# Expert biases packed into one three-quadrant tile, with the bias matmuls of the MoE loop regrouped and issued ahead

A Trainium2 kernel in raw Bass, reviewed for correctness before it was run.

## The reference

~~~python
import jax, jax.numpy as jnp
from jax import lax
import numpy as np
D_MODEL = 1024
BATCH = 1
SEQ = 256
DEPTH = 1
D_MIX = D_MODEL
HEAD_DIM = 64
G_WIDTH = D_MIX // 4
R_WIDTH = 3 * D_MIX // 8
M_WIDTH = D_MIX - G_WIDTH - R_WIDTH
G_HEADS = G_WIDTH // HEAD_DIM
R_HEADS = R_WIDTH // HEAD_DIM
M_HEADS = M_WIDTH // HEAD_DIM
CHUNK = 128
W_LORA = 64
A_LORA = 64
G_LORA = 128
CONV_K = 3
G_PROJ = 2 * G_WIDTH
R_PROJ = 3 * R_WIDTH + W_LORA + A_LORA + G_LORA
M_PROJ = 4 * M_WIDTH + 4 * M_HEADS
P_IN = G_PROJ + R_PROJ + M_PROJ
N_EXPERTS = 32
TOP_K = 4
D_FF = D_MODEL
SWIGLU_LIMIT = 7.0
SWIGLU_ALPHA = 1.702
MOE_BLOCK = 256
LN_EPS = 1e-5
RWKV_GN_EPS = 64e-5
DEEPNORM_ALPHA = (2 * DEPTH) ** 0.25
DEEPNORM_BETA = (8 * DEPTH) ** -0.25
kernel_name = 'hybrid_gmlp_rwkv7_mlstm_moe_encoder'
def _head_norm(t, eps):
    t = t.astype(jnp.float32)
    mu = jnp.mean(t, -1, keepdims=True)
    var = jnp.mean(jnp.square(t - mu), -1, keepdims=True)
    return (t - mu) * lax.rsqrt(var + eps)
def _layer_norm(x, g, b):
    return (_head_norm(x, LN_EPS) * g + b).astype(x.dtype)
def _bidir(t):
    return jnp.stack([t, jnp.flip(t, axis=1)])
def _flip_bwd(t):
    return jnp.stack([t[0], jnp.flip(t[1], axis=1)])
def _merge_dirs(t):
    return t[0] + jnp.flip(t[1], axis=1)
def _centred_dwconv(x, w, b):
    r = w.shape[0] // 2
    sn = x.shape[1]
    xp = jnp.pad(x, ((0, 0), (r, r), (0, 0)))
    y = b
    for j in range(w.shape[0]):
        y = y + xp[:, j:j + sn] * w[j]
    return y
def gmlp_mixer(p, ln_g, ln_b, ws, bs):
    bn, sn, _ = p.shape
    p = jax.nn.gelu(p.astype(jnp.float32), approximate=False)
    u, v = p[..., :G_WIDTH], p[..., G_WIDTH:]
    v = _head_norm(v, LN_EPS) * ln_g + ln_b
    vc = v.reshape(bn, sn // CHUNK, CHUNK, G_HEADS, HEAD_DIM)
    y = jnp.einsum('hpq,bcqhe->bcphe', ws, vc) + jnp.transpose(bs)[None, None, :, :, None]
    return u * y.reshape(bn, sn, G_WIDTH)
def _wkv7_step(state, inp):
    r, w, k, v, a, b = inp
    sa = jnp.einsum('phvk,phk->phv', state, a)
    state = state * w[:, :, None, :] + sa[..., None] * b[:, :, None, :] + v[..., None] * k[:, :, None, :]
    return state, jnp.einsum('phvk,phk->phv', state, r)
def rwkv7_mixer(p, mu, w0, w2, a0, a2, g2, k_k, k_a, r_k, ln_g, ln_b):
    bn, sn, _ = p.shape
    pf = p.astype(jnp.float32)
    p_prev = jnp.pad(pf, ((0, 0), (1, 0), (0, 0)))[:, :-1]
    p_next = jnp.pad(pf, ((0, 0), (0, 1), (0, 0)))[:, 1:]
    pf = pf + mu[0] * (p_prev - pf) + mu[1] * (p_next - pf)
    o3 = 3 * R_WIDTH
    r, k, v, wd, ad, gd = jnp.split(pf, [R_WIDTH, 2 * R_WIDTH, o3, o3 + W_LORA, o3 + W_LORA + A_LORA], axis=-1)
    w_log = -jax.nn.softplus(-(w0[:, None, None] + jnp.einsum('bsr,drc->dbsc', jnp.tanh(wd), w2))) - 0.5
    decay = jnp.exp(-jnp.exp(w_log))
    iclr = jax.nn.sigmoid(a0[:, None, None] + jnp.einsum('bsr,drc->dbsc', ad, a2))
    gate = jax.nn.sigmoid(gd) @ g2
    hs = lambda t: t.reshape(t.shape[:-1] + (R_HEADS, HEAD_DIM))
    kk = hs(k * k_k)
    kk = kk / jnp.maximum(jnp.sqrt(jnp.sum(kk * kk, -1, keepdims=True)), 1e-12)
    k_dir = hs(k * (1.0 + (iclr - 1.0) * k_a))
    r_h, v_h = hs(r), hs(v)
    kk2 = _bidir(kk)
    tm = lambda t: jnp.moveaxis(t, 2, 0).reshape(sn, 2 * bn, R_HEADS, HEAD_DIM)
    xs = (tm(_bidir(r_h)), tm(_flip_bwd(hs(decay))), tm(_flip_bwd(k_dir)), tm(_bidir(v_h)),
          tm(-kk2), tm(kk2 * _flip_bwd(hs(iclr))))
    state0 = jnp.zeros((2 * bn, R_HEADS, HEAD_DIM, HEAD_DIM), jnp.float32)
    _, out = lax.scan(_wkv7_step, state0, xs)
    out = _merge_dirs(jnp.moveaxis(out.reshape(sn, 2, bn, R_HEADS, HEAD_DIM), 0, 2))
    out = _head_norm(out, RWKV_GN_EPS).reshape(bn, sn, R_WIDTH) * ln_g + ln_b
    bonus = jnp.sum(jnp.sum(r_h * k_dir * r_k, -1, keepdims=True), 0) * v_h
    return (out + bonus.reshape(bn, sn, R_WIDTH)) * gate
def mlstm_mixer(p, conv_w, conv_b, gate_b, ln_g):
    bn, sn, _ = p.shape
    nc = sn // CHUNK
    pf = p.astype(jnp.float32)
    qk, v, o, gates = jnp.split(pf, [2 * M_WIDTH, 3 * M_WIDTH, 4 * M_WIDTH], axis=-1)
    qk = jax.nn.silu(_centred_dwconv(qk, conv_w, conv_b))
    hs = lambda t: t.reshape(t.shape[:-1] + (M_HEADS, HEAD_DIM))
    q = hs(qk[..., :M_WIDTH])
    k = hs(qk[..., M_WIDTH:]) * HEAD_DIM ** -0.5
    v = hs(v)
    gates = (gates + gate_b).reshape(bn, sn, 2, 2, M_HEADS)
    ig = _flip_bwd(jnp.moveaxis(gates[:, :, 0], 2, 0))
    lf = _flip_bwd(jnp.moveaxis(jax.nn.log_sigmoid(gates[:, :, 1]), 2, 0))
    ch = lambda t: t.reshape(2 * bn, nc, CHUNK, M_HEADS, HEAD_DIM).transpose(1, 0, 3, 2, 4)
    chg = lambda t: t.reshape(2 * bn, nc, CHUNK, M_HEADS).transpose(1, 0, 3, 2)
    xs = (ch(_bidir(q)), ch(_bidir(k)), ch(_bidir(v)), chg(ig), chg(lf))
    tril = jnp.tril(jnp.ones((CHUNK, CHUNK), dtype=bool))
    def chunk_step(carry, inp):
        c_st, n_st, m_st = carry
        qc, kc, vc, igc, lfc = inp
        bcum = jnp.cumsum(lfc, axis=-1)
        dmat = jnp.where(tril, bcum[..., :, None] - bcum[..., None, :] + igc[..., None, :], -jnp.inf)
        inter = bcum + m_st[..., None]
        m_t = jnp.maximum(jnp.max(dmat, -1), inter)
        sc = jnp.einsum('phtd,phsd->phts', qc, kc) * jnp.exp(dmat - m_t[..., None])
        w_inter = jnp.exp(inter - m_t)
        num = jnp.einsum('phts,phsd->phtd', sc, vc) + w_inter[..., None] * jnp.einsum('phtd,phde->phte', qc, c_st)
        den = jnp.sum(sc, -1) + w_inter * jnp.einsum('phtd,phd->pht', qc, n_st)
        h = num / jnp.maximum(jnp.abs(den), jnp.exp(-m_t))[..., None]
        b_last = bcum[..., -1]
        lw = b_last[..., None] - bcum + igc
        m_new = jnp.maximum(b_last + m_st, jnp.max(lw, -1))
        wts = jnp.exp(lw - m_new[..., None])
        dec = jnp.exp(b_last + m_st - m_new)
        c_st = dec[..., None, None] * c_st + jnp.einsum('phs,phsd,phse->phde', wts, kc, vc)
        n_st = dec[..., None] * n_st + jnp.einsum('phs,phsd->phd', wts, kc)
        return (c_st, n_st, m_new), h
    carry0 = (jnp.zeros((2 * bn, M_HEADS, HEAD_DIM, HEAD_DIM), jnp.float32),
              jnp.zeros((2 * bn, M_HEADS, HEAD_DIM), jnp.float32),
              jnp.zeros((2 * bn, M_HEADS), jnp.float32))
    _, hseq = lax.scan(chunk_step, carry0, xs)
    hseq = hseq.transpose(1, 0, 3, 2, 4).reshape(2, bn, sn, M_HEADS, HEAD_DIM)
    h = _head_norm(_merge_dirs(hseq), LN_EPS).reshape(bn, sn, M_WIDTH) * ln_g
    return jax.nn.sigmoid(o) * h
def _moe(x, router_w, router_b, w1, b1, w2, b2):
    bn, sn, d = x.shape
    t = bn * sn
    xf = x.reshape(t, d)
    logits = (xf @ router_w).astype(jnp.float32) + router_b
    top_v, top_i = lax.top_k(logits, TOP_K)
    gate = jax.nn.softmax(top_v, axis=-1)
    na = t * TOP_K
    flat_e = top_i.reshape(na)
    flat_t = jnp.arange(na, dtype=jnp.int32) // TOP_K
    flat_g = gate.reshape(na)
    order = jnp.argsort(flat_e)
    se, st, sg = flat_e[order], flat_t[order], flat_g[order]
    counts = jnp.bincount(flat_e, length=N_EXPERTS)
    start = jnp.cumsum(counts) - counts
    pcounts = (counts + MOE_BLOCK - 1) // MOE_BLOCK * MOE_BLOCK
    pend = jnp.cumsum(pcounts)
    pstart = pend - pcounts
    dest = pstart[se] + jnp.arange(na, dtype=jnp.int32) - start[se]
    nb = -(-na // MOE_BLOCK) + N_EXPERTS
    row_t = jnp.zeros((nb * MOE_BLOCK,), jnp.int32).at[dest].set(st)
    row_g = jnp.zeros((nb * MOE_BLOCK,), jnp.float32).at[dest].set(sg)
    block_e = jnp.minimum(jnp.searchsorted(pend, jnp.arange(nb, dtype=jnp.int32) * MOE_BLOCK, side='right'), N_EXPERTS - 1)
    xs = xf[row_t].reshape(nb, MOE_BLOCK, d)
    def expert_block(args):
        xb, e = args
        hdn = xb @ w1[e] + b1[e]
        g_, u_ = hdn[:, :D_FF], hdn[:, D_FF:]
        g_ = jnp.minimum(g_, SWIGLU_LIMIT)
        u_ = jnp.clip(u_, -SWIGLU_LIMIT, SWIGLU_LIMIT)
        return ((u_ + 1.0) * (g_ * jax.nn.sigmoid(g_ * SWIGLU_ALPHA))) @ w2[e] + b2[e]
    ys = lax.map(expert_block, (xs, block_e)).reshape(nb * MOE_BLOCK, d)
    y = jnp.zeros((t, d), x.dtype).at[row_t].add((ys * row_g[:, None]).astype(x.dtype))
    return y.reshape(bn, sn, d)
def setup_inputs(seed: int = 0) -> dict:
    key = jax.random.key(seed)
    ks = iter(jax.random.split(key, 48))
    L = DEPTH
    nrm = lambda shape, s: jax.random.normal(next(ks), shape, jnp.float32) * s
    gain = lambda shape: 1.0 + nrm(shape, 0.1)
    x = nrm((BATCH, SEQ, D_MODEL), 1.0)
    w_in = nrm((L, D_MODEL, P_IN), D_MODEL ** -0.5)
    gmlp_ln_g = gain((L, G_WIDTH))
    gmlp_ln_b = nrm((L, G_WIDTH), 0.02)
    gmlp_ws = nrm((L, G_HEADS, CHUNK, CHUNK), CHUNK ** -0.5)
    gmlp_bs = gain((L, G_HEADS, CHUNK))
    rwkv_mu = jax.random.uniform(next(ks), (L, 2, R_PROJ), jnp.float32, 0.0, 0.5)
    rwkv_w0 = jax.random.uniform(next(ks), (L, 2, R_WIDTH), jnp.float32, -6.0, 1.0)
    rwkv_w2 = nrm((L, 2, W_LORA, R_WIDTH), 0.5 * W_LORA ** -0.5)
    rwkv_a0 = nrm((L, 2, R_WIDTH), 0.1)
    rwkv_a2 = nrm((L, 2, A_LORA, R_WIDTH), A_LORA ** -0.5)
    rwkv_g2 = nrm((L, G_LORA, R_WIDTH), G_LORA ** -0.5)
    rwkv_k_k = 0.85 + nrm((L, R_WIDTH), 0.1)
    rwkv_k_a = gain((L, R_WIDTH))
    rwkv_r_k = nrm((L, R_HEADS, HEAD_DIM), 0.1)
    rwkv_ln_g = gain((L, R_WIDTH))
    rwkv_ln_b = nrm((L, R_WIDTH), 0.02)
    mlstm_conv_w = nrm((L, CONV_K, 2 * M_WIDTH), CONV_K ** -0.5)
    mlstm_conv_b = nrm((L, 2 * M_WIDTH), 0.02)
    ib = nrm((L, 2, M_HEADS), 0.1)
    fb = jnp.linspace(3.0, 6.0, M_HEADS, dtype=jnp.float32) + nrm((L, 2, M_HEADS), 0.1)
    mlstm_gate_b = jnp.stack([ib, fb], axis=1).reshape(L, 4 * M_HEADS)
    mlstm_ln_g = gain((L, M_WIDTH))
    w_out = nrm((L, D_MIX, D_MODEL), DEEPNORM_BETA * D_MIX ** -0.5)
    ln1_g = gain((L, D_MODEL))
    ln1_b = nrm((L, D_MODEL), 0.02)
    router_w = nrm((L, D_MODEL, N_EXPERTS), D_MODEL ** -0.5)
    router_b = nrm((L, N_EXPERTS), 0.01)
    exp_w1 = nrm((L, N_EXPERTS, D_MODEL, 2 * D_FF), D_MODEL ** -0.5)
    exp_b1 = nrm((L, N_EXPERTS, 2 * D_FF), 0.02)
    exp_w2 = nrm((L, N_EXPERTS, D_FF, D_MODEL), DEEPNORM_BETA * D_FF ** -0.5)
    exp_b2 = nrm((L, N_EXPERTS, D_MODEL), 0.02)
    ln2_g = gain((L, D_MODEL))
    ln2_b = nrm((L, D_MODEL), 0.02)
    return {'x': x, 'w_in': w_in, 'gmlp_ln_g': gmlp_ln_g, 'gmlp_ln_b': gmlp_ln_b, 'gmlp_ws': gmlp_ws,
            'gmlp_bs': gmlp_bs, 'rwkv_mu': rwkv_mu, 'rwkv_w0': rwkv_w0, 'rwkv_w2': rwkv_w2,
            'rwkv_a0': rwkv_a0, 'rwkv_a2': rwkv_a2, 'rwkv_g2': rwkv_g2, 'rwkv_k_k': rwkv_k_k,
            'rwkv_k_a': rwkv_k_a, 'rwkv_r_k': rwkv_r_k, 'rwkv_ln_g': rwkv_ln_g, 'rwkv_ln_b': rwkv_ln_b,
            'mlstm_conv_w': mlstm_conv_w, 'mlstm_conv_b': mlstm_conv_b, 'mlstm_gate_b': mlstm_gate_b,
            'mlstm_ln_g': mlstm_ln_g, 'w_out': w_out, 'ln1_g': ln1_g, 'ln1_b': ln1_b,
            'router_w': router_w, 'router_b': router_b, 'exp_w1': exp_w1, 'exp_b1': exp_b1,
            'exp_w2': exp_w2, 'exp_b2': exp_b2, 'ln2_g': ln2_g, 'ln2_b': ln2_b}
def reference(x, w_in, gmlp_ln_g, gmlp_ln_b, gmlp_ws, gmlp_bs, rwkv_mu, rwkv_w0, rwkv_w2, rwkv_a0,
              rwkv_a2, rwkv_g2, rwkv_k_k, rwkv_k_a, rwkv_r_k, rwkv_ln_g, rwkv_ln_b, mlstm_conv_w,
              mlstm_conv_b, mlstm_gate_b, mlstm_ln_g, w_out, ln1_g, ln1_b, router_w, router_b,
              exp_w1, exp_b1, exp_w2, exp_b2, ln2_g, ln2_b):
    for l in range(DEPTH):
        proj = jnp.einsum('bsd,dp->bsp', x, w_in[l])
        pg, pr, pm = jnp.split(proj, [G_PROJ, G_PROJ + R_PROJ], axis=-1)
        y_g = gmlp_mixer(pg, gmlp_ln_g[l], gmlp_ln_b[l], gmlp_ws[l], gmlp_bs[l])
        y_r = rwkv7_mixer(pr, rwkv_mu[l], rwkv_w0[l], rwkv_w2[l], rwkv_a0[l], rwkv_a2[l], rwkv_g2[l],
                          rwkv_k_k[l], rwkv_k_a[l], rwkv_r_k[l], rwkv_ln_g[l], rwkv_ln_b[l])
        y_m = mlstm_mixer(pm, mlstm_conv_w[l], mlstm_conv_b[l], mlstm_gate_b[l], mlstm_ln_g[l])
        groups = jnp.concatenate([y_g.astype(x.dtype), y_r.astype(x.dtype), y_m.astype(x.dtype)], axis=-1)
        mix = jnp.einsum('bsc,cd->bsd', groups, w_out[l])
        x = _layer_norm(DEEPNORM_ALPHA * x + mix, ln1_g[l], ln1_b[l])
        ffn = _moe(x, router_w[l], router_b[l], exp_w1[l], exp_b1[l], exp_w2[l], exp_b2[l])
        x = _layer_norm(DEEPNORM_ALPHA * x + ffn, ln2_g[l], ln2_b[l])
    return x
_drawn_inputs = setup_inputs
def setup_inputs(seed=0):
    import zlib
    import numpy as np
    out = dict(_drawn_inputs(seed))
    spreads = {}
    factors = {'gmlp_ln_b': 4.6,
     'rwkv_w2': 4.585,
     'rwkv_a0': 3.976,
     'rwkv_k_k': 2.81,
     'rwkv_ln_b': 5.304,
     'mlstm_conv_b': 4.736,
     'router_b': 4.191,
     'exp_b1': 8.0,
     'exp_b2': 6.41,
     'ln2_b': 2.757}
    for name, (base, spread) in spreads.items():
        noise = np.random.default_rng([zlib.crc32(name.encode()), seed]).standard_normal(out[name].shape)
        drawn = base * np.exp(spread * noise) if base else spread * noise
        out[name] = __import__('jax').numpy.asarray(drawn.astype(out[name].dtype))
    for name, factor in factors.items():
        out[name] = (out[name] * factor).astype(out[name].dtype)
    return out
~~~

## The kernel before

This version passed the check below.

Parts that the change does not touch are left out, as marked.

~~~python
import numpy as np
import concourse.bass as bass
from concourse import mybir
from contextlib import ExitStack
P = 128
D = 1024
S = 256
KD = D // P
NCH = S // P
HD = 64
RH = 6
RW = RH * HD
NP = RH // 2
GW = 256
NE = 32
TOPK = 4
SLOTS = 64
AHEAD = 8
MAXPASS = S // SLOTS
F = 1024
R0 = 512
M0 = R0 + 3 * RW + 256
PIN = M0 + 4 * RW + 24
LEVELS = (2, 4, 8, 16, 32, 64)
KAPPA = float(np.exp(-0.5))
ALPHA = 2.0 ** 0.25
LN_EPS = 1e-5
GN_EPS = 64e-5
BIG = 1e30
C_ID, C_BONE = 0, 128
C_MASK2 = 256
C_GM = C_MASK2 + 512
C_X2 = C_GM + 2 * len(LEVELS) * P
C_HSEL = C_X2 + 2 * P
C_SELM = C_HSEL + 2
C_ONES = C_SELM + RH * P
C_IOTA = C_ONES + P
NCONST = C_IOTA + P
# ... lines 39 to 62 left out
ROWS = {}
# ... lines 64 to 68 left out
NROWS = _n
T_TILES = ([("C", 0, "v", 2), ("C", 128, "wa", 0), ("C", 256, "gd", 0)]
# ... lines 71 to 73 left out
MU_COL = {"r": 0, "k": 3, "v": 6, "wa": 9, "gd": 10}
NR = 11
NT = len(T_TILES)
PIECES = {"C": (R0 + 1024, 384, 2), "A": (R0, 512, 3), "B": (R0 + 512, 512, 4), "D": (M0, 512, 5),
          "E": (M0 + 512, 256, 0), "F": (M0 + 768, 384, 1), "G": (M0 + 1152, 408, 0), "H": (0, 512, 1)}
FILLS = ((0, 2, 0), (0, 3, 1), (1, 2, 0), (1, 3, 1), (0, 0, 2), (0, 1, 0), (1, 0, 2), (1, 1, 0))
OUT_ORDER = ((0, 1), (5, 6), (7, 2), (3, 4))
TOK_TILES = [(p, c) for p in "FGH" for c in range(NCH)]
def encoder_kernel(nc, t, out, dbg=None):
    f32 = mybir.dt.float32
    i32 = mybir.dt.int32
    ALU = mybir.AluOpType
    ACT = mybir.ActivationFunctionType
    X = mybir.AxisListType.X
    ctx = ExitStack()
    with ctx:
        def sem(name):
            return ctx.enter_context(nc.semaphore(name))
        SLOT = 4096
        ring = ctx.enter_context(nc.sbuf_tensor("ring", [P, 6 * SLOT], f32))
        POOLN = 28620
        pool_t = ctx.enter_context(nc.sbuf_tensor("pool", [P, POOLN], f32))
        bank = [ctx.enter_context(nc.psum_tensor(f"bank{i}", [P, 512], f32)) for i in range(8)]
        npass_i = ctx.enter_context(nc.sbuf_tensor("npass_i", [P, 1], i32))
        top = [0]
        def carve(n):
            o = top[0]
            top[0] += n
            assert top[0] <= POOLN, top[0]
            return o
        def view(o, *shape):
            n = int(np.prod(shape))
            a = pool_t[:, o:o + n]
            names = "abcd"[:len(shape)]
            if len(shape) == 1:
                return a
            return a.rearrange(f"p ({' '.join(names)}) -> p {' '.join(names)}",
                               **{k: v for k, v in zip(names[1:], shape[1:])})
        def rview(slot, o, *shape):
# ... lines 113 to 115 left out
            if len(shape) == 1:
                return a
            return a.rearrange(f"p ({' '.join(names)}) -> p {' '.join(names)}",
                               **{k: v for k, v in zip(names[1:], shape[1:])})
        def pview(b, o, *shape):
# ... lines 121 to 123 left out
            if len(shape) == 1:
                return a
            return a.rearrange(f"p ({' '.join(names)}) -> p {' '.join(names)}",
                               **{k: v for k, v in zip(names[1:], shape[1:])})
        def spread(a, n):
            return a.unsqueeze(len(a.shape)).broadcast_to(list(a.shape) + [n])
        cst = view(carve(NCONST), NCONST)
        x_tok = view(carve(2048), NCH, D)
# ... lines 132 to 199 left out
        srel = rview(4, 0, 2, S)
        s_exc = rview(4, 512, 2, S)
        e_inc = rview(4, 1024, 2, S)
        gsq = rview(3, 3584, NCH, GW)
        e_inv = rview(4, 1536, 2, S)
        kdir = rview(4, 2048, 2, S)
        tmpk = rview(4, 2560, 2, S)
        rrk = rview(4, 3072, S)
        kka = rview(4, 3328, S)
        kds = rview(4, 3584, S)
        ar_ = [rview(5, 1024 * b, 2, NCH, 2, P) for b in range(2)]
        ktz = [rview(5, 2048 + 512 * h, 2, NCH, P) for h in range(2)]
        btz = [rview(5, 3072 + 512 * h, 2, NCH, P) for h in range(2)]
        wout = [rview(h, 0, KD, 512) for h in range(2)]
        ln4 = view(o_s, 4, D)
        top[0] = o_m
        rw = view(carve(KD * NE), KD, NE)
        rb = view(carve(NE), NE)
        b2 = view(carve(D), D)
        lg = view(carve(NCH * NE), NCH, NE)
        mx = view(carve(NCH * 8), NCH, 8)
        mgt = view(carve(NCH * NE), NCH, NE)
        meq = view(carve(NCH * NE), NCH, NE)
        mcum = view(carve(NCH * NE), NCH, NE)
        msk = view(carve(NCH * NE), NCH, NE)
        gates = view(carve(NCH * NE), NCH, NE)
        al_id = view(carve(P), P)
        posm = view(carve(NCH * (NE * MAXPASS + 1)), NCH, NE * MAXPASS + 1)
        gatex = view(carve(NCH * (NE * MAXPASS + 1)), NCH, NE * MAXPASS + 1)
        small = view(carve(32), 32)
        b1 = view(carve(2 * F), 2 * F)
        hot = view(carve(NE * MAXPASS + 1), NE * MAXPASS + 1)
        sel = view(carve(NCH * SLOTS), NCH, SLOTS)
        esel = view(carve(SLOTS), SLOTS)
        gsel = view(carve(NCH * P), NCH, P)
        xsr = view(carve(512), 512)
        xs = view(carve(512), 4, P)
        gT = view(carve(S), S)
        hr = view(carve(512), 512)
        ur = view(carve(512), 512)
        sg = view(carve(512), 512)
        hT = view(carve(512), 4, P)
        ysb = view(carve(512), 512)
        bns = view(carve(2 * NCH * 6), NCH, 2, 6)
        mvar = view(carve(4), NCH, 2)
        assert top[0] <= POOLN
        w1s = [rview(q, 0, 2, 2 * F) for q in range(4)]
        w2s = [rview(4 + h, 0, 4, D) for h in range(2)]
        assert top[0] + SLOT <= POOLN
        w1x = [view(o, 2, 2 * F) for o in (top[0], o_s, o_xT)]
        ident = cst[:, C_ID:C_ID + P]
        bones = cst[:, C_BONE:C_BONE + P]
        ones = cst[:, C_ONES:C_ONES + P]
        hsel = cst[:, C_HSEL:C_HSEL + 2]
        def mask2(d):
            return cst[:, C_MASK2 + 256 * d:C_MASK2 + 256 * d + 256]
        def tri(d, inclusive):
            o = C_MASK2 + 256 * d + P * inclusive
            return cst[:, o:o + P]
        def gmask(d, n):
            o = C_GM + (d * len(LEVELS) + n) * P
            return cst[:, o:o + P]
        def par(name, i):
            return pcol[:, ROWS[name] + i:ROWS[name] + i + 1]
        LNO = {"gg": (0, GW), "gb": (GW, GW), "rg": (2 * GW, RW), "rb": (2 * GW + RW, RW),
               "mg": (2 * GW + 2 * RW, RW)}
# ... lines 266 to 347 left out
        s_gts = sem("gate_selection_transposed")
        s_gtev = sem("gate_selection_evacuated")
        s_w1 = sem("w1_piece_used")
        s_hg = sem("gate_half_ready")
# ... lines 352 to 371 left out
        s_msk_c = sem("masks_loaded")
        s_bias = sem("expert_biases_loaded")
        s_late2 = sem("ln2_loaded")
        s_bev = sem("bonus_sums_read")
# ... lines 376 to 379 left out
        s_al = sem("scaled_identity_ready")
        s_esel = sem("expert_row_selector_ready")
        s_esu = sem("expert_row_selector_used")
        s_dch = sem("dve_step")
        s_ach = sem("act_step")
# ... lines 385 to 391 left out
        def row_bc(a):
            return a.unsqueeze(0).broadcast_to([P, a.shape[0]])
        block = ctx.enter_context(nc.Block())
        NPAR = 11
        @block.sync
        def _(sp):
# ... lines 398 to 430 left out
            def last_parts(e, it):
                sp.wait_ge(s_w1, it * 4)
                load_slot(e, 3, False)
                for q in range(4, 6):
                    sp.wait_ge(s_w2, it * 2 + (q - 5))
                    load_slot(e, q, False)
            def from_second(it0):
                with sp.Fori(0, AHEAD // 2) as e2:
                    for odd in range(2):
                        e = e2 * 2 + odd
                        first_parts(e + 2, it0 + e + 2, odd)
                        last_parts(e + 1, it0 + e + 1)
                last_parts(AHEAD + 1, it0 + (AHEAD + 1))
                with sp.Fori(AHEAD // 2, NE // 2 - 1) as e2:
                    for odd in range(2):
                        e = e2 * 2 + odd
                        first_parts(e + 2, it0 + e + 2, odd)
                        last_parts(e + 2, it0 + e + 2)
            sp.wait_ge(s_ot, NP)
            for q in (2, 3, 5):
                load_slot(0, q, False)
            sp.wait_ge(s_grp, 7)
            for i, name in enumerate(("ln1_g", "ln1_b")):
                sp.dma_start(ln4[:, i], row_bc(t[name][0])).then_inc(s_late, 16)
            sp.dma_start(rw, t["router_w"][0].rearrange("(k p) e -> p k e", p=P)).then_inc(s_late, 16)
            sp.dma_start(rb, row_bc(t["router_b"][0])).then_inc(s_late, 16)
            sp.dma_start(b2[0:NE], t["exp_b2"][0]).then_inc(s_bias, 16)
            sp.dma_start(b1[0:NE], t["exp_b1"][0]).then_inc(s_bias, 16)
            load_slot(0, 4, False)
            load_slot(1, 0, True)
            sp.wait_ge(s_mix, 4)
            for q in (0, 1):
                load_slot(0, q, False)
            sp.wait_ge(s_x1, NCH)
            load_slot(1, 1, True)
            sp.wait_ge(s_lg, 1)
            load_slot(1, 2, True)
            from_second(0)
            sp.wait_ge(s_moe, 2)
            npass = sp.value_load(npass_i[0:1, 0:1], min_val=1, max_val=MAXPASS)
            with sp.If(npass > 1):
                with sp.Fori(1, npass) as p:
                    first_parts(0, p * NE, False)
                    last_parts(0, p * NE)
                    first_parts(1, p * NE + 1, True)
                    from_second(p * NE)
# ... lines 477 to 484 left out
        def _(act):
            A = nc.scalar.activation
# ... lines 487 to 506 left out
            def base_of(i):
# ... lines 508 to 516 left out
                else:
                    A(base[:, i % 2], bank[i % 4][:, 0:S], ACT.Identity, bias=par("cb", j),
                      scale=par("cw", 6 + j)).then_inc(s_base, 1)
            def z_sigmoids(pt):
                act.wait_ge(s_z, pt + 1)
                b = 4 + 2 * (pt % 2)
                for d in range(2):
                    A(sigw[:, pt, d], bank[b][:, S * d:S * d + S], ACT.Sigmoid, bias=par("w0", 3 * d + pt))
                    last = A(icl[:, pt, d], bank[b + 1][:, S * d:S * d + S], ACT.Sigmoid,
                             bias=par("a0", 3 * d + pt))
                last.then_inc(s_sig, 1)
            for i in range(NR):
# ... lines 529 to 590 left out
            act.wait_ge(s_ach, 1)
            A(row1[0:6], row1[0:6], ACT.Ln, bias=1.0).then_inc(s_gact, 1)
            def factors(h):
                act.wait_ge(s_arg, h + 1)
                A(ebuf, ebuf, ACT.Exp, scale=-1.0).then_inc(s_de, 1)
            for pt in range(NP):
                for d in range(2):
                    act.wait_ge(s_bk, 2 * pt + d + 1)
                    for h in range(2):
                        hc = slice(HD * h, HD * h + HD)
                        last = A(bktok[:, d, :, hc], pview(4 * d + 2, 0, 2, 2, P)[:, :, h, hc], ACT.Copy)
                    last.then_inc(s_bkev, 1)
# ... lines 603 to 674 left out
            with act.Fori(0, npass) as p:
                with act.Fori(0, NE) as e:
                    it = p * NE + e
                    act.wait_ge(s_gts, it + 1)
                    A(gT, bank[6][:, 0:S], ACT.Copy).then_inc(s_gtev, 1)
                    act.wait_ge(s_hg, it + 1)
                    A(sg, hr, ACT.Sigmoid, scale=1.702).then_inc(s_hs, 1)
# ... lines 682 to 692 left out
        def _(pe):
# ... lines 694 to 838 left out
            for pt in range(NP):
# ... lines 840 to 857 left out
                for d in range(2):
                    pe.wait_ge(s_gps, 2 * pt + d + 1)
                    for j in range(4):
                        last = tr(pview(1 + 4 * d, 0, 4, P)[:, j], xmT[:, d, j], ident)
                    last.then_inc(s_x2, 1)
                for n in range(len(LEVELS)):
# ... lines 864 to 899 left out
                def v_of(c, h):
                    return vtok[:, c, HD * (2 * pt + h):HD * (2 * pt + h) + HD]
                for step in range(2):
                    for d in range(2):
# ... lines 904 to 907 left out
                        if step == 1:
                            mm(w[:, 0:P], ar[:, d, c, 0], hst[:, d], start=True, stop=False)
                        for h in range(2):
                            last = mm(w[:, HD * h:HD * h + HD], nqT[:, d, 2 * h + c, 0:P], v_of(c, h), start=(step == 0),
# ... lines 912 to 922 left out
                    if step == 0:
                        for d in range(2):
                            pe.wait_ge(s_uev, 4 * pt + d + 1)
                            for h in range(2):
                                hp = slice(HD * h, HD * h + HD)
                                mm(bank[4 * d][hp, 0:HD], bktok[:, d, 0, hp], ubuf[:, d, 2 * h + d], start=True, stop=False)
                                last = mm(bank[4 * d][hp, 0:HD], bktok[:, d, 1, hp], v_of(d, h), start=False, stop=True)
                            last.then_inc(s_h, 1)
                pe.wait_ge(s_uev, 4 * pt + 4)
                if pt == NP - 1:
                    pe.wait_ge(s_grp, 5)
                for c in range(NCH):
                    for d in range(2):
                        for h in range(2):
                            j = 2 * h + c
                            mm(bank[3][HD * h:HD * h + HD, P * c:P * c + P], ubuf[:, d, j], mpT[:, d, j, P:2 * P],
                               start=(d == 0), stop=False)
                        for h in range(2):
                            j = 2 * h + c
                            mm(bank[3][HD * h:HD * h + HD, P * c:P * c + P], v_of(c, h), nqT[:, d, j, P:2 * P],
                               start=False, stop=False)
                    last = mm(bank[3][:, P * c:P * c + P], hst[:, 1 - c], ar[:, 1 - c, c, 1], start=False, stop=True)
                last.then_inc(s_o, 1)
            pe.wait_ge(s_wout, 32)
            for g, (ka, kb) in enumerate(OUT_ORDER):
                pe.wait_ge(s_grp, 7 if g == 3 else 6)
                for n, k in enumerate((ka, kb)):
                    for c in range(NCH):
                        last = tr(pview(g, 0, 2, S)[:, n, P * c:P * c + P], grp[:, c, P * k:P * k + P], ident)
                last.then_inc(s_gT, 1)
                if g == 2:
                    scans_turned(NP - 1)
                    pe.wait_ge(s_gTe, 3)
                    for c in range(NCH):
                        if c == 1:
                            pe.wait_ge(s_oev, NP)
                        for hf in range(2):
                            for k in range(6):
                                mm(bank[4 + 2 * c + hf][:, :], xT[:, k, P * c:P * c + P],
                                   wout[hf][:, OUT_ORDER[k // 2][k % 2]], start=(k == 0), stop=False)
            pe.wait_ge(s_gTe, 4)
            for c in range(NCH):
                for hf in range(2):
                    for k in (6, 7):
                        last = mm(bank[4 + 2 * c + hf][:, :], xT[:, k, P * c:P * c + P],
                                  wout[hf][:, OUT_ORDER[k // 2][k % 2]], start=False, stop=(k == 7))
                    last.then_inc(s_mix, 1)
            pe.wait_ge(s_late, 16 * 4)
            for c in range(NCH):
                pe.wait_ge(s_x1, c + 1)
                for q in range(2):
                    for k in range(4):
                        last = tr(pview(2 * c + q, 0, 4, P)[:, k], x_tok[:, c, P * (4 * q + k):P * (4 * q + k + 1)], ident)
                    last.then_inc(s_x1t, 1)
                for k in range(KD):
# ... lines 978 to 982 left out
            for c in range(NCH):
                for hf in range(2):
                    mm(bank[2 * c + hf][:, :], al_id, x_tok[:, c, 512 * hf:512 * hf + 512], start=True, stop=False,
                       skip_group_check=True)
            pe.wait_ge(s_msk, 1)
            mm(bank[5][:, 0:NE], tri(0, 0), msk[:, 0], start=True, stop=True)
            mm(bank[5][:, NE:2 * NE], ones, msk[:, 0], start=True, stop=False)
            mm(bank[5][:, NE:2 * NE], tri(0, 0), msk[:, 1], start=False, stop=True)
            mm(bank[5][:, 2 * NE:3 * NE], ones, msk[:, 0], start=True, stop=False)
            mm(bank[5][:, 2 * NE:3 * NE], ones, msk[:, 1], start=False, stop=True).then_inc(s_pos, 1)
            def gather_rows():
                for c in range(NCH):
                    for hf in range(2):
                        last = mm(bank[7][SLOTS * hf:SLOTS * hf + SLOTS, :], sel[:, c], x_tok[:, c, 512 * hf:512 * hf + 512],
                                  start=(c == 0), stop=(c == NCH - 1))
                last.then_inc(s_gath, 1)
            def gather_turn(n):
                pe.wait_ge(s_xsr, n)
                for j in range(4):
                    last = tr(pview(7, 0, 4, P)[:, j], xsr[:, P * j:P * j + P], ident)
                last.then_inc(s_gtr2, 1)
            def combine(c, stop):
                for hf in range(2):
                    hp = slice(SLOTS * hf, SLOTS * hf + SLOTS)
                    last = mm(bank[2 * c + hf][:, :], gT[hp, P * c:P * c + P], ysb[hp, :], start=False, stop=stop,
                              skip_group_check=True)
                return last
            def expert(it, turn, odd):
                pe.wait_ge(s_esel, it + 1)
                for g in range(2):
                    for hf in range(2):
                        hp = slice(SLOTS * hf, SLOTS * hf + SLOTS)
                        mm(bank[4 + g][hp, :], esel[0:NE], b1[0:NE, F * g + 512 * hf:F * g + 512 * hf + 512],
                           start=True, stop=False)
                pe.wait_ge(s_xs, it + 1)
                for q in range(4):
                    if q < 3:
                        pe.wait_ge((s_slotx if odd else s_slot)[q], turn * 16 + 16)
                    else:
                        pe.wait_ge(s_slot[q], it * 16 + 16)
                    w = w1x[q] if odd and q < 3 else w1s[q]
                    for k in (2 * q, 2 * q + 1):
                        lhs = xs[:, k % 4, SLOTS * (k // 4):SLOTS * (k // 4) + SLOTS]
                        for g in range(2):
                            for hf in range(2):
                                hp = slice(SLOTS * hf, SLOTS * hf + SLOTS)
                                o = F * g + 512 * hf
                                last = mm(bank[4 + g][hp, :], lhs, w[:, k % 2, o:o + 512], start=False,
                                          stop=(k == KD - 1))
                    last.then_inc(s_w1, 1)
                    if q == 0:
                        pe.wait_ge(s_yev, it + 1)
                        for c in range(NCH):
                            combine(c, False)
                    if q == 1:
                        pe.wait_ge(s_gsel, it + 1)
                        for c in range(NCH):
                            last = tr(bank[6][:, P * c:P * c + P], gsel[:, c], ident)
                        last.then_inc(s_gts, 1)
                pe.wait_ge(s_sel, it + 2)
                gather_rows()
                pe.wait_ge(s_gtev, it + 1)
                for hf in range(2):
                    last = mm(bank[6][SLOTS * hf:SLOTS * hf + SLOTS, :], esel[0:NE], b2[0:NE, 512 * hf:512 * hf + 512],
                              start=True, stop=False)
                last.then_inc(s_esu, 1)
                pe.wait_ge(s_ht, it + 1)
                for j in range(4):
                    last = tr(pview(4, 0, 4, P)[:, j], hr[:, P * j:P * j + P], ident)
                last.then_inc(s_htr, 1)
                gather_turn(it + 2)
                pe.wait_ge(s_htev, it + 1)
                for k in range(KD):
                    if k % 4 == 0:
                        pe.wait_ge(s_slot[4 + k // 4], it * 16 + 16)
                    for hf in range(2):
                        last = mm(bank[6][SLOTS * hf:SLOTS * hf + SLOTS, :],
                                  hT[:, k % 4, SLOTS * (k // 4):SLOTS * (k // 4) + SLOTS],
                                  w2s[k // 4][:, k % 4, 512 * hf:512 * hf + 512], start=False, stop=(k == KD - 1))
                    if k % 4 == 3:
                        last.then_inc(s_w2, 1)
            pe.wait_ge(s_sel, 1)
            gather_rows()
            gather_turn(1)
            pe.wait_ge(s_bias, 32)
            pe.wait_ge(s_zero, 1)
            pe.wait_ge(s_moe, 2)
            npass = pe.value_load(npass_i[0:1, 0:1], min_val=1, max_val=MAXPASS)
            with pe.Fori(0, npass) as p:
                with pe.Fori(0, NE // 2) as e2:
                    for odd in range(2):
                        expert(p * NE + e2 * 2 + odd, p * (NE // 2) + e2, odd)
            pe.wait_ge(s_yev, npass * NE + 1)
            for c in range(NCH):
                combine(c, True).then_inc(s_all, 1)
        @block.gpsimd
        def _(pool):
            nc.gpsimd.memset(hst, 0.0)
            nc.gpsimd.memset(mv[:, :, :, HD:HD + 1], 1.0).then_inc(s_one, 1)
            pool.wait_ge(s_piece["B"], 16)
            for k, src in (("gg", "gmlp_ln_g"), ("gb", "gmlp_ln_b"), ("rg", "rwkv_ln_g"), ("rb", "rwkv_ln_b"),
                           ("mg", "mlstm_ln_g")):
                o, n = LNO[k]
                pool.dma_start(lnb[:, o:o + n], row_bc(t[src][0])).then_inc(s_lnb, 16)
            def mask_factors(h):
# ... lines 1088 to 1092 left out
            for pt in range(NP):
                for d in range(2):
                    pool.wait_ge(s_prev, 8 * pt + 2 + 2 * d)
                    m = mpT[:, d, :, 0:P]
                    nc.gpsimd.tensor_tensor(m, m, ident.unsqueeze(1).broadcast_to([P, 4, P]), ALU.add).then_inc(s_pch, 1)
                    pool.wait_ge(s_pch, 2 * pt + d + 1)
                    x2 = cst[:, C_X2 + P * d:C_X2 + P * d + P]
# ... lines 1100 to 1106 left out
        def _(dve):
            steps = [0]
            norms = [0]
            V = nc.vector
# ... lines 1111 to 1114 left out
            def norm_a(which, a, tmp, w, eps):
                g = a.shape[1]
                mean, var = stat[which][0][:, 0:g], stat[which][1][:, 0:g]
                link(V.tensor_reduce(mean, a, X, ALU.add))
                link(V.tensor_scalar(mean, mean, 1.0 / w, None, ALU.mult))
                link(V.tensor_tensor(a, a, spread(mean, w), ALU.subtract))
                link(V.tensor_tensor(tmp, a, a, ALU.mult))
# ... lines 1122 to 1128 left out
            def flat(a):
                return a.rearrange("p c h e -> p (c h) e")
            def rows(key, pt):
                o = LNO[key][0] + P * pt
                return wide(lnb[:, o:o + P], 2)
            def wide(a, n):
                return a.unsqueeze(1).broadcast_to([P, n] + list(a.shape[1:]))
            dve.wait_ge(s_ptr, 1)
            V.tensor_copy(wsT, pview(5, 0, 4, P))
# ... lines 1138 to 1141 left out
            link(V.scalar_tensor_tensor(own, m0, -1.0, m1, ALU.mult, ALU.subtract))
            V.tensor_scalar(own, own, 1.0, None, ALU.add).then_inc(s_pev, 1)
            def shifted(i):
                dve.wait_ge(s_base, i + 1)
# ... lines 1146 to 1160 left out
            for j in range(NP):
                last = V.tensor_scalar(kkraw[:, j], kT[:, j], par("kk", j), None, ALU.mult)
            link(last)
            V.tensor_tensor(kksq, kkraw, kkraw, ALU.mult).then_inc(s_sq, 1)
# ... lines 1165 to 1167 left out
            kkf = kk.rearrange("p a s -> p (a s)")
            V.tensor_scalar(kkf[:, 0:512], bank[6][:, :], 1e-24, None, ALU.max).then_inc(s_kmx, 1)
            V.tensor_scalar(kkf[:, 512:768], bank[7][:, 0:S], 1e-24, None, ALU.max).then_inc(s_kmx, 1)
            for i in range(13, NT):
                shifted(i)
# ... lines 1173 to 1176 left out
            def prep_scan(pt):
                dve.wait_ge(s_sig, pt + 1)
                for d in range(2):
                    for c in range(NCH):
                        o = srel[:, d, P * c:P * c + P]
                        i = sigw[:, pt, d, P * c:P * c + P]
                        if d:
                            o, i = o[:, ::-1], i[:, ::-1]
                        last = V.tensor_tensor_scan(o, ones, i, 0.0, ALU.mult, ALU.add)
                link(last)
            def prep_relative(pt):
                s4 = srel.rearrange("p d (c t) -> p d c t", c=NCH)
                V.tensor_scalar(sref[:, 0], s4[:, 0, :, P - 1], 0.5, None, ALU.mult)
                link(V.tensor_scalar(sref[:, 1], s4[:, 1, :, 0], 0.5, None, ALU.mult))
                V.tensor_tensor(gam[:, pt % 2], sref[:, :, 0], sref[:, :, 1], ALU.add)
                sf = srel.rearrange("p d (c t) -> p (d c) t", c=NCH)
# ... lines 1193 to 1201 left out
            def prep_operands(pt):
# ... lines 1203 to 1206 left out
                def by_chunk(a):
                    return a.rearrange("p d (c t) -> p d c t", c=NCH)
                for h in range(2):
                    own_half = hsel[:, h:h + 1]
# ... lines 1211 to 1275 left out
            def divide(h):
# ... lines 1277 to 1279 left out
                nd = pview(7, 0, 2, NCH, 65)
                link(V.tensor_scalar(den, nd[:, :, :, HD], -1.0, None, ALU.mult))
                link(V.tensor_tensor(den, den, nd[:, :, :, HD], ALU.max))
                link(V.tensor_tensor(den, den, emt[:, :, :, h], ALU.max))
# ... lines 1284 to 1371 left out
            def layer_norm(c, which, src):
# ... lines 1373 to 1376 left out
                link(V.bn_aggr(mvar[:, c], bns[:, c].rearrange("p a b -> p (a b)")))
                V.tensor_scalar(mvar[:, c, 1:2], mvar[:, c, 1:2], LN_EPS, None, ALU.add).then_inc(s_var2, 1)
                for hf in range(2):
                    last = V.scalar_tensor_tensor(a[hf], src[hf], mvar[:, c, 0:1],
                                                  ln4[:, 2 * which, 512 * hf:512 * hf + 512], ALU.subtract, ALU.mult)
                link(last)
                dve.wait_ge(s_std2, 2 * which + c + 1)
                return V.scalar_tensor_tensor(x_tok[:, c], x_tok[:, c], mvar[:, c, 1:2], ln4[:, 2 * which + 1],
                                              ALU.mult, ALU.add)
            dve.wait_ge(s_late, 16 * 4)
            for c in range(NCH):
                dve.wait_ge(s_mix, 2 * c + 2)
                for hf in range(2):
                    xh = x_tok[:, c, 512 * hf:512 * hf + 512]
                    last = V.scalar_tensor_tensor(xh, xh, ALPHA, bank[4 + 2 * c + hf][:, :], ALU.mult, ALU.add)
                link(last)
                layer_norm(c, 0, [x_tok[:, c, 0:512], x_tok[:, c, 512:1024]]).then_inc(s_x1, 1)
            iota = cst[:, C_IOTA:C_IOTA + P]
            V.tensor_scalar(al_id, ident, ALPHA, None, ALU.mult).then_inc(s_al, 1)
            for i in range(MAXPASS):
                V.tensor_copy(hot[0:NE, NE * i:NE * i + NE], ident[0:NE, 0:NE])
            link(V.memset(hot[0:NE, NE * MAXPASS:], 0.0))
            V.tensor_scalar(esel[0:NE], ones[0:NE, 0:SLOTS], hot[0:NE, 0:1], None, ALU.mult).then_inc(s_esel, 1)
            dve.wait_ge(s_lg, 1)
            link(V.tensor_tensor(lg, pview(4, 0, NCH, NE), wide(rb, NCH), ALU.add))
            for c in range(NCH):
                last = V.max(mx[:, c], lg[:, c])
            link(last)
            v4 = mx[:, :, TOPK - 1:TOPK].broadcast_to([P, NCH, NE])
            V.tensor_scalar(small[:, 0:2], mx[:, :, 0], -1.0, None, ALU.mult).then_inc(s_rexp_in, 1)
            V.tensor_tensor(mgt, lg, v4, ALU.is_gt)
            link(V.tensor_tensor(meq, lg, v4, ALU.is_equal))
            V.tensor_reduce(small[:, 4:6], mgt, X, ALU.add)
            for c in range(NCH):
                last = V.tensor_tensor_scan(mcum[:, c], ones[:, 0:NE], meq[:, c], 0.0, ALU.mult, ALU.add)
            link(last)
            link(V.tensor_scalar(small[:, 4:6], small[:, 4:6], -1.0, float(TOPK), ALU.mult, ALU.add))
            link(V.tensor_tensor(mcum, mcum, spread(small[:, 4:6], NE), ALU.is_le))
            link(V.tensor_tensor(meq, meq, mcum, ALU.mult))
            V.tensor_tensor(msk, mgt, meq, ALU.add).then_inc(s_msk, 1)
            dve.wait_ge(s_msk, 1)
# ... lines 1418 to 1423 left out
            link(V.scalar_tensor_tensor(mcum, pview(5, 0, NCH, NE), 1.0, msk, ALU.add, ALU.mult))
            for i in range(MAXPASS):
                last = V.tensor_scalar(posm[:, :, NE * i:NE * i + NE], mcum, -1.0 - SLOTS * i, None, ALU.add)
                if i == 0:
                    link(last)
                    for c in range(NCH):
                        last = V.tensor_scalar(sel[:, c], iota[:, 0:SLOTS], posm[:, c, 0:1], None, ALU.is_equal)
                    last.then_inc(s_sel, 1)
            for i in range(MAXPASS):
                V.tensor_copy(gatex[:, :, NE * i:NE * i + NE], gates)
            V.memset(posm[:, :, NE * MAXPASS:], -1.0)
            link(V.memset(gatex[:, :, NE * MAXPASS:], 0.0))
            V.tensor_reduce(small[:, 12:13], bank[5][:, 2 * NE:3 * NE], X, ALU.max).then_inc(s_moe, 1)
            dve.wait_ge(s_moe, 1)
            link(V.tensor_scalar(small[:, 16:17], small[:, 12:13], float(SLOTS), None, ALU.is_gt))
            for i in range(2, MAXPASS):
                link(V.scalar_tensor_tensor(small[:, 16:17], small[:, 12:13], float(SLOTS * i), small[:, 16:17],
                                            ALU.is_gt, ALU.add))
            V.tensor_scalar(npass_i[:, :], small[:, 16:17], 1.0, None, ALU.add).then_inc(s_moe, 1)
            dve.wait_ge(s_moe, 2)
            npass = dve.value_load(npass_i[0:1, 0:1], min_val=1, max_val=MAXPASS)
            with dve.Fori(0, npass) as p:
                with dve.Fori(0, NE) as e:
                    it = p * NE + e
                    dve.wait_ge(s_w1, it * 4 + 1)
                    for c in range(NCH):
                        last = V.tensor_scalar(gsel[:, c], iota, posm[:, c, bass.ds(it, 1)],
                                               gatex[:, c, bass.ds(it, 1)], ALU.is_equal, ALU.mult)
                    last.then_inc(s_gsel, 1)
                    for c in range(NCH):
                        last = V.tensor_scalar(sel[:, c], iota[:, 0:SLOTS], posm[:, c, bass.ds(it + 1, 1)], None,
                                               ALU.is_equal)
                    last.then_inc(s_sel, 1)
                    dve.wait_ge(s_w1, it * 4 + 4)
                    V.tensor_scalar(hr, bank[4][:, :], 7.0, None, ALU.min).then_inc(s_hg, 1)
                    V.tensor_scalar(ur, bank[5][:, :], 7.0, -7.0, ALU.min, ALU.max).then_inc(s_hu, 1)
                    dve.wait_ge(s_hs, it + 1)
                    V.tensor_tensor(hr, hr, sg, ALU.mult).then_inc(s_hm, 1)
                    dve.wait_ge(s_hu, it + 1)
                    dve.wait_ge(s_hm, it + 1)
                    V.scalar_tensor_tensor(hr, ur, 1.0, hr, ALU.add, ALU.mult).then_inc(s_ht, 1)
                    dve.wait_ge(s_esu, it + 1)
                    V.tensor_scalar(esel[0:NE], ones[0:NE, 0:SLOTS], hot[0:NE, bass.ds(it + 1, 1)], None,
                                    ALU.mult).then_inc(s_esel, 1)
            dve.wait_ge(s_late2, 32)
            for c in range(NCH):
                dve.wait_ge(s_all, c + 1)
                layer_norm(c, 1, [bank[2 * c + hf][:, :] for hf in range(2)]).then_inc(s_fin, 1)
_INS = ["x", "w_in", "gmlp_ln_g", "gmlp_ln_b", "gmlp_ws", "gmlp_bs", "rwkv_mu", "rwkv_w0", "rwkv_w2", "rwkv_a0",
        "rwkv_a2", "rwkv_g2", "rwkv_k_k", "rwkv_k_a", "rwkv_r_k", "rwkv_ln_g", "rwkv_ln_b", "mlstm_conv_w",
        "mlstm_conv_b", "mlstm_gate_b", "mlstm_ln_g", "w_out", "ln1_g", "ln1_b", "router_w", "router_b",
        "exp_w1", "exp_b1", "exp_w2", "exp_b2", "ln2_g", "ln2_b"]
DEBUG = False
def kernel(**inputs):
    import concourse.bacc as bacc
    from concourse.bass_utils import run_bass_kernel_spmd
    nc = bacc.Bacc("TRN2", target_bir_lowering=False, num_devices=1)
    f32 = mybir.dt.float32
    arrays, t = {}, {}
    for name in _INS:
        a = np.ascontiguousarray(inputs[name])
        arrays[f"in_{name}"] = a
        t[name] = nc.dram_tensor(f"in_{name}", a.shape, mybir.dt.from_np(a.dtype), kind="ExternalInput").ap()
    arrays["in_consts"] = constants()
    t["consts"] = nc.dram_tensor("in_consts", (P, NCONST), f32, kind="ExternalInput").ap()
    out = nc.dram_tensor("out", (1, S, D), f32, kind="ExternalOutput").ap()
    dbg = {"grp": nc.dram_tensor("dbg_grp", (S, D), f32, kind="ExternalOutput").ap()} if DEBUG else None
    encoder_kernel(nc, t, out, dbg)
    r = run_bass_kernel_spmd(nc, [arrays], core_ids=[0])
    return r.results[0]["out"]
~~~

## The change

The change packs both halves of `exp_b1` and all of `exp_b2` into one `bias` tile on partitions 0-31, 32-63 and 64-95, which frees 2048 columns of the pool. A three-block one-hot table `hot`, whose third block is shifted by one column, lets a single `esel` select `b1` of the next expert and `b2` of the current one. The bias matmuls then run together in `bias_rows(3)` at the tail of each expert, so the next expert starts straight on its `w1` products. Expert 0 gets its `b1` rows from `bias_rows(2)` ahead of the loop.

~~~diff
--- before.py
+++ after.py
@@ -214,9 +214,8 @@
         ln4 = view(o_s, 4, D)
         top[0] = o_m
         rw = view(carve(KD * NE), KD, NE)
         rb = view(carve(NE), NE)
-        b2 = view(carve(D), D)
         lg = view(carve(NCH * NE), NCH, NE)
         mx = view(carve(NCH * 8), NCH, 8)
         mgt = view(carve(NCH * NE), NCH, NE)
         meq = view(carve(NCH * NE), NCH, NE)
@@ -226,9 +225,9 @@
         al_id = view(carve(P), P)
         posm = view(carve(NCH * (NE * MAXPASS + 1)), NCH, NE * MAXPASS + 1)
         gatex = view(carve(NCH * (NE * MAXPASS + 1)), NCH, NE * MAXPASS + 1)
         small = view(carve(32), 32)
-        b1 = view(carve(2 * F), 2 * F)
+        bias = view(carve(F), F)
         hot = view(carve(NE * MAXPASS + 1), NE * MAXPASS + 1)
         sel = view(carve(NCH * SLOTS), NCH, SLOTS)
         esel = view(carve(SLOTS), SLOTS)
         gsel = view(carve(NCH * P), NCH, P)
@@ -453,10 +452,11 @@
             for i, name in enumerate(("ln1_g", "ln1_b")):
                 sp.dma_start(ln4[:, i], row_bc(t[name][0])).then_inc(s_late, 16)
             sp.dma_start(rw, t["router_w"][0].rearrange("(k p) e -> p k e", p=P)).then_inc(s_late, 16)
             sp.dma_start(rb, row_bc(t["router_b"][0])).then_inc(s_late, 16)
-            sp.dma_start(b2[0:NE], t["exp_b2"][0]).then_inc(s_bias, 16)
-            sp.dma_start(b1[0:NE], t["exp_b1"][0]).then_inc(s_bias, 16)
+            for g in range(2):
+                sp.dma_start(bias[NE * g:NE * g + NE], t["exp_b1"][0][:, F * g:F * g + F]).then_inc(s_bias, 16)
+            sp.dma_start(bias[2 * NE:3 * NE], t["exp_b2"][0]).then_inc(s_bias, 16)
             load_slot(0, 4, False)
             load_slot(1, 0, True)
             sp.wait_ge(s_mix, 4)
             for q in (0, 1):
@@ -1006,15 +1006,16 @@
                     hp = slice(SLOTS * hf, SLOTS * hf + SLOTS)
                     last = mm(bank[2 * c + hf][:, :], gT[hp, P * c:P * c + P], ysb[hp, :], start=False, stop=stop,
                               skip_group_check=True)
                 return last
+            def bias_rows(n):
+                for g in range(n):
+                    gp = slice(NE * g, NE * g + NE)
+                    for hf in range(2):
+                        last = mm(bank[4 + g][SLOTS * hf:SLOTS * hf + SLOTS, :], esel[gp],
+                                  bias[gp, 512 * hf:512 * hf + 512], start=True, stop=False)
+                return last
             def expert(it, turn, odd):
-                pe.wait_ge(s_esel, it + 1)
-                for g in range(2):
-                    for hf in range(2):
-                        hp = slice(SLOTS * hf, SLOTS * hf + SLOTS)
-                        mm(bank[4 + g][hp, :], esel[0:NE], b1[0:NE, F * g + 512 * hf:F * g + 512 * hf + 512],
-                           start=True, stop=False)
                 pe.wait_ge(s_xs, it + 1)
                 for q in range(4):
                     if q < 3:
                         pe.wait_ge((s_slotx if odd else s_slot)[q], turn * 16 + 16)
@@ -1040,19 +1041,17 @@
                             last = tr(bank[6][:, P * c:P * c + P], gsel[:, c], ident)
                         last.then_inc(s_gts, 1)
                 pe.wait_ge(s_sel, it + 2)
                 gather_rows()
-                pe.wait_ge(s_gtev, it + 1)
-                for hf in range(2):
-                    last = mm(bank[6][SLOTS * hf:SLOTS * hf + SLOTS, :], esel[0:NE], b2[0:NE, 512 * hf:512 * hf + 512],
-                              start=True, stop=False)
-                last.then_inc(s_esu, 1)
                 pe.wait_ge(s_ht, it + 1)
                 for j in range(4):
                     last = tr(pview(4, 0, 4, P)[:, j], hr[:, P * j:P * j + P], ident)
                 last.then_inc(s_htr, 1)
                 gather_turn(it + 2)
+                pe.wait_ge(s_esel, it + 2)
+                pe.wait_ge(s_gtev, it + 1)
                 pe.wait_ge(s_htev, it + 1)
+                bias_rows(3).then_inc(s_esu, 1)
                 for k in range(KD):
                     if k % 4 == 0:
                         pe.wait_ge(s_slot[4 + k // 4], it * 16 + 16)
                     for hf in range(2):
@@ -1063,10 +1062,12 @@
                         last.then_inc(s_w2, 1)
             pe.wait_ge(s_sel, 1)
             gather_rows()
             gather_turn(1)
-            pe.wait_ge(s_bias, 32)
+            pe.wait_ge(s_bias, 48)
             pe.wait_ge(s_zero, 1)
+            pe.wait_ge(s_esel, 1)
+            bias_rows(2).then_inc(s_esu, 1)
             pe.wait_ge(s_moe, 2)
             npass = pe.value_load(npass_i[0:1, 0:1], min_val=1, max_val=MAXPASS)
             with pe.Fori(0, npass) as p:
                 with pe.Fori(0, NE // 2) as e2:
@@ -1392,12 +1393,16 @@
                 link(last)
                 layer_norm(c, 0, [x_tok[:, c, 0:512], x_tok[:, c, 512:1024]]).then_inc(s_x1, 1)
             iota = cst[:, C_IOTA:C_IOTA + P]
             V.tensor_scalar(al_id, ident, ALPHA, None, ALU.mult).then_inc(s_al, 1)
+            link(V.memset(hot[0:3 * NE], 0.0))
             for i in range(MAXPASS):
-                V.tensor_copy(hot[0:NE, NE * i:NE * i + NE], ident[0:NE, 0:NE])
-            link(V.memset(hot[0:NE, NE * MAXPASS:], 0.0))
-            V.tensor_scalar(esel[0:NE], ones[0:NE, 0:SLOTS], hot[0:NE, 0:1], None, ALU.mult).then_inc(s_esel, 1)
+                for g in range(3):
+                    gp = slice(NE * g, NE * g + NE)
+                    o = NE * i + (g == 2)
+                    last = V.tensor_copy(hot[gp, o:o + NE], ident[gp, gp])
+            link(last)
+            V.tensor_scalar(esel[0:3 * NE], ones[0:3 * NE, 0:SLOTS], hot[0:3 * NE, 0:1], None, ALU.mult).then_inc(s_esel, 1)
             dve.wait_ge(s_lg, 1)
             link(V.tensor_tensor(lg, pview(4, 0, NCH, NE), wide(rb, NCH), ALU.add))
             for c in range(NCH):
                 last = V.max(mx[:, c], lg[:, c])
@@ -1453,19 +1458,19 @@
                     for c in range(NCH):
                         last = V.tensor_scalar(sel[:, c], iota[:, 0:SLOTS], posm[:, c, bass.ds(it + 1, 1)], None,
                                                ALU.is_equal)
                     last.then_inc(s_sel, 1)
+                    dve.wait_ge(s_esu, it + 1)
+                    V.tensor_scalar(esel[0:3 * NE], ones[0:3 * NE, 0:SLOTS], hot[0:3 * NE, bass.ds(it + 1, 1)], None,
+                                    ALU.mult).then_inc(s_esel, 1)
                     dve.wait_ge(s_w1, it * 4 + 4)
                     V.tensor_scalar(hr, bank[4][:, :], 7.0, None, ALU.min).then_inc(s_hg, 1)
                     V.tensor_scalar(ur, bank[5][:, :], 7.0, -7.0, ALU.min, ALU.max).then_inc(s_hu, 1)
                     dve.wait_ge(s_hs, it + 1)
                     V.tensor_tensor(hr, hr, sg, ALU.mult).then_inc(s_hm, 1)
                     dve.wait_ge(s_hu, it + 1)
                     dve.wait_ge(s_hm, it + 1)
                     V.scalar_tensor_tensor(hr, ur, 1.0, hr, ALU.add, ALU.mult).then_inc(s_ht, 1)
-                    dve.wait_ge(s_esu, it + 1)
-                    V.tensor_scalar(esel[0:NE], ones[0:NE, 0:SLOTS], hot[0:NE, bass.ds(it + 1, 1)], None,
-                                    ALU.mult).then_inc(s_esel, 1)
             dve.wait_ge(s_late2, 32)
             for c in range(NCH):
                 dve.wait_ge(s_all, c + 1)
                 layer_norm(c, 1, [bank[2 * c + hf][:, :] for hf in range(2)]).then_inc(s_fin, 1)
~~~

## The check

The check is the build for the chip, then a run in the instruction-level simulator with its race detector on. The run must end, and the outputs must be finite and agree with the reference within bounds. The ways it can end:

A. it passes
B. a data race: two accesses to the same memory (SBUF, PSUM or DRAM) that nothing orders, a PSUM bank conflict among them
C. a semaphore race: a wait that different increments can meet, or an increment or clear that is not ordered with a wait and can change what the wait sees
D. deadlock or hang: instructions wait on each other for ever, whether the build finds the cycle, the simulator stops, or the run times out
E. NaN or inf turns up in an output or on the way
F. wrong values: finite, but they differ from the reference by more than the check allows
G. a read of memory that was never written or still holds another tile's data, or an access out of bounds
H. the build refuses the kernel: no space, an operand or instruction that the hardware rules do not allow, or a check of the builder such as low-precision accumulation
I. the chip stops the program with an error

## The review, before the run

**Least trusted place: bank 5 before the loop.** `bias_rows(2)` writes all 512 columns of `bank[4]` and `bank[5]`. It stands before `pe.wait_ge(s_moe, 2)`; the old bias matmuls were inside `expert`, after that wait.

Bank 5 still holds the routing counts. DVE reads them twice:
- `pview(5, 0, NCH, NE)` feeds `mcum`. It is linked and precedes the first `s_sel` increment, so `pe.wait_ge(s_sel, 1)` covers it.
- `V.tensor_reduce(small[:, 12:13], bank[5][:, 2 * NE:3 * NE], X, ALU.max).then_inc(s_moe, 1)` comes after that increment, behind three `posm` writes, four `gatex` copies and two memsets.

Before writing bank 5, PE now waits for `s_sel` 1, `s_xsr` 1, `s_bias` 48, `s_zero` 1 and `s_esel` 1. DVE raises `s_sel` 1 and `s_esel` 1 before the reduce, and `s_bias` comes from DMAs. No DVE increment after the reduce is awaited until `s_moe`, which is too late.

The remaining paths are `s_xsr` and `s_zero`, whose producers are in omitted lines. `s_xsr` must come from ACT evacuating bank 7. If ACT makes its first `xsr` copy after its own `s_moe` wait, the edge exists. PE and DVE both load `npass` directly before their `Fori`, and the first gather was hoisted ahead of that load on PE. ACT very likely does the same, and then nothing orders the reduce against the write.

By time the reduce probably finishes first, since PE has four 512-column gather matmuls, an ACT copy and four transposes to go. Values would then be right, but a detector that follows semaphores reports columns 64-95 of bank 5. The Trainium skill's page "PSUM — Partial Sum Buffer" also calls for semaphore-guarding PSUM by bank and quadrant.

**Bank 4 before the loop.** Its only visible earlier reader is the linked `lg` add, before `s_sel` 1. Safe.

**Banks 4 and 5 in the loop.** DVE reads them into `hr` and `ur`. `s_ht` follows `dve.wait_ge(s_hu, it + 1)`, and PE waits for `s_ht` before `bias_rows(3)`. The transposed `hr` in bank 4 is covered by `s_htev`. Safe.

**Bank 6.** The old `ysb` evacuation is covered by `s_yev` at `q == 0`, and the `gT` evacuation by `s_gtev`. Safe.

**Semaphore counts.** `s_esu` is 1 after the prologue and it+2 after expert `it`. DVE waits it+1 before replacing `esel`, so the previous use is over. `s_esel` is 1 initially and it+2 after DVE trip `it`, which PE awaits. DVE builds `esel` after `s_w1` reaches 4·it+1, which needs nothing later from PE, so there is no cycle. Three bias DMAs give 48.

**One-hot table.** Blocks 0 and 1 have ones at column 32i+j, block 2 at 32i+1+j. Column it+1 therefore selects `b1` of it+1 and `b2` of it. The last copy ends at 32·3+1+32 = 129, the exact width of `hot`. Column 0 of block 2 is zero but unused by `bias_rows(2)`. The memset is linked before the copies and the last copy before `esel`.

**Matmul operands.** `esel[gp]` and `bias[gp]` share start partitions 0, 32 and 64; outputs start at 0 or 64. Different row groups go to different banks, which avoids the row-tile collision. `start=True` clears only the bank and quadrants written, and the two `hf` halves use separate quadrants.

**Last trip.** `bias_rows(3)` leaves banks 4 and 5 in an open group that no one reads. Harmless.

**Pool layout.** `w1x[0]` moves down 2048 columns, still at or above `o_m`. It is loaded after `s_grp` 7, when the region is already reused for `rw` and `rb`. Probably safe; the omitted zeroing of `ysb` and `gT` is a small doubt.

**Numerics.** The same bias terms are added first, as before. No unwritten partitions are read, since rows 96-127 are never used.

Chances: A 17, B 73, C 2, D 2, E 1, F 2, G 1, H 2, I 0.

Forecast: B.

## The result

The version failed with a data race.

~~~text
PsumBankConflict: PSUM bank conflict (core 0): PE WRITE(bank5) and the earlier DVE READ(bank5) both use PSUM bank 5, partitions 0-31, and nothing orders them: the earlier instruction is DVE instruction #442 and engine PE is only synchronized with DVE instructions through #432. Two engines may not access one 2048-byte PSUM bank within the same 32-partition quadrant at the same time, reads included and whether or not their bytes overlap (here partitions 0-127 on DVE and 0-63 on PE): the bank is one single-ported RAM per partition and the hardware does not arbitrate. On trn2 the NEFF runs to completion and NRT reports TRAINIUM_NC_ERROR_TYPE_PSUM_COLLISION (NRT_EXEC_COMPLETED_WITH_ERR, code 1004), a colliding read can return corrupted data and a colliding Activation or DVE write is mostly dropped; measured for every pairing of a PE write, an Activation read or write and a DVE read or write in one block, clean across quadrants and across banks. Order the two with a semaphore wait, or put them on different banks. (neuron-cc's scheduler fences such pairs, in a pass concourse does not run; Tile serializes the accesses to each PSUM bank.)
Prior Instruction I-3505 : DVE TensorReduce wait:S[dve_step]>=159 out=[dt.float32@pool_set+15753:[[28620, 128], [1, 1]]] in=[dt.float32@bank5_set+64:[[512, 128], [1, 32]]] op=AluOpType.max axis=AxisListType.X  update:S[routing_ready]++1
Current Instruction I-2442 :  PE Matmult out=[dt.float32@bank5_set:[[512, 64], [1, 512]]] in=[dt.float32@pool_set+931613:[[28620, 32], [1, 512]], dt.float32@pool_set+932894:[[28620, 32], [1, 64]]] start_tensor_calc=True stop_tensor_calc=False tile_size=(32, 64) tile_position=(32, 0) 
~~~

## The repair

A later version passed the same check. Against the failing version:

~~~diff
--- before.py
+++ after.py
@@ -1059,21 +1059,21 @@
                                   hT[:, k % 4, SLOTS * (k // 4):SLOTS * (k // 4) + SLOTS],
                                   w2s[k // 4][:, k % 4, 512 * hf:512 * hf + 512], start=False, stop=(k == KD - 1))
                     if k % 4 == 3:
                         last.then_inc(s_w2, 1)
             pe.wait_ge(s_sel, 1)
             gather_rows()
             gather_turn(1)
             pe.wait_ge(s_bias, 48)
             pe.wait_ge(s_zero, 1)
+            pe.wait_ge(s_moe, 2)
             pe.wait_ge(s_esel, 1)
             bias_rows(2).then_inc(s_esu, 1)
-            pe.wait_ge(s_moe, 2)
             npass = pe.value_load(npass_i[0:1, 0:1], min_val=1, max_val=MAXPASS)
             with pe.Fori(0, npass) as p:
                 with pe.Fori(0, NE // 2) as e2:
                     for odd in range(2):
                         expert(p * NE + e2 * 2 + odd, p * (NE // 2) + e2, odd)
             pe.wait_ge(s_yev, npass * NE + 1)
             for c in range(NCH):
                 combine(c, True).then_inc(s_all, 1)
         @block.gpsimd
~~~

## Why

**The fault.** The change moved the first `b1` matmuls out of `expert` into the prologue, as `bias_rows(2).then_inc(s_esu, 1)`. That line stands before `pe.wait_ge(s_moe, 2)`. In the version before, the same rows were written inside `expert`, after that wait.

At this point `bank[5]` still holds the routing counts. DVE has one read of them left:

`V.tensor_reduce(small[:, 12:13], bank[5][:, 2 * NE:3 * NE], X, ALU.max).then_inc(s_moe, 1)`

The message names this pair. The DVE read starts at bank 5 offset 64, which is 2·32, and takes 32 columns with `op=AluOpType.max`. The PE write has `tile_position=(32, 0)`, 64 output partitions and 512 columns. In `bias_rows` that is `g = 1`, `hf = 0`: rows 32-63 of `esel` and `bias`, into partitions 0-63 of `bank[5]`.

**The arithmetic.** The message says PE is synchronized with DVE only through #432, and the read is #442. With `MAXPASS = S // SLOTS = 4`, the printed DVE order after the `sel` write that carries `last.then_inc(s_sel, 1)` is:
- three more `posm` writes, for `i` = 1, 2, 3;
- four `gatex` copies;
- two memsets;
- the reduce, which is the tenth.

If each call counts as one instruction, the `s_sel` increment sits at #432. PE's newest knowledge of DVE is therefore `pe.wait_ge(s_sel, 1)`. The first `s_esel` increment is earlier still. The waits on `s_xsr`, `s_bias` and `s_zero` brought no later DVE edge, although some of their producers are in omitted lines.

The clash is over the bank and its quadrants. The bytes also overlap here, since the matmul writes all 512 columns.

**The repair.** It moves one line, `pe.wait_ge(s_moe, 2)`, above `bias_rows(2)`. In the printed code `s_moe` gets its first increment from the reduce itself. It gets its second from the `npass_i` write, which follows `dve.wait_ge(s_moe, 1)`. A count of 2 therefore means that the reduce has completed and its read is over.

This is a cure. It adds the missing order between the last reader and the new writer, and it keeps the order that `value_load` of `npass_i` needs. Waiting for `s_moe` at 1 before `bias_rows(2)` would order this pair as well (not run).

The packed `bias` tile, the shifted `hot` table, the three-block `esel`, the count of 48, the `s_esu` and `s_esel` waits and `bias_rows(3)` are unchanged by the repair. They have nothing to do with this failure. The repaired version passed the same check with them in place.

**Not settled.** The detector called the read the earlier access, so this run gives no sign of wrong values. The price of the repair in lost overlap is not shown.

## On a chip

It can do harm on trn2: the Trainium skill's page "PSUM — Partial Sum Buffer" reports that a TensorE write and a VectorE read that overlap in one bank and quadrant raise `PSUM_COLLISION`, and that a colliding read mostly returns wrong data. The reduce feeds `npass_i`, so a bad read could give a wrong number of passes. Whether the two overlap in time on a chip is not shown; PE must first gather and transpose, which makes an overlap less likely but does not exclude it.

## The review in hindsight

The review named the right pair of accesses and the right letter. The deciding step was to list every semaphore that PE awaits before `bias_rows(2)` and to set each against the last DVE read of bank 5: "No DVE increment after the reduce is awaited until `s_moe`, which is too late." It also counted the instructions between the `s_sel` increment and the reduce as three, four and two. That places the reduce ten after the increment, the distance between #432 and #442 in the message.

It left the paths through `s_xsr` and `s_zero` open, because the producer lines are omitted, and judged the first from where the other engines load `npass`. The tool's #432 shows that neither path carried a later DVE edge.

One statement on a safe buffer is loose: "Its only visible earlier reader is the linked `lg` add" for bank 4. The residual add with `bank[4 + 2 * c + hf][:, :]` also reads bank 4, in the `c = 0` trip. It comes earlier on DVE than the `s_sel` increment, so the conclusion stands.

## What to carry to other kernels

When a matmul is hoisted out of a loop into a prologue, list the waits it used to stand behind and find, for each output bank, the last read that those waits covered. A wait that seems to serve only a register load, such as `s_moe` before `value_load`, may also be the only order between a reader and the next writer of a PSUM bank. Take the reader's position in its engine's program and check that the writer awaits, directly or through another engine, an increment carried by that read, by a later engine instruction or by a later drain; an increment on a trailing nop does not by itself, with no wait or drain before it, show that the read is over. Expected timing does not replace that edge, and disjoint columns of one bank and quadrant would not help either.
